# A change to a kernel

A Trainium2 kernel in Tile for eight cores. Each change is traced through the code before it is run; then its result is given, and at the end why.

## The inputs

From the reference program:

~~~python
D_MODEL = 1024
BATCH = 1
SEQ = 256
DEPTH = 1
SB_HEADS = 8
SB_HEAD_DIM = 64
SB_WIDTH = SB_HEADS * SB_HEAD_DIM
DIFF_HEADS = 4
DIFF_HEAD_DIM = 64
DIFF_V_DIM = 2 * DIFF_HEAD_DIM
DIFF_QK_WIDTH = DIFF_HEADS * 2 * DIFF_HEAD_DIM
DIFF_V_WIDTH = DIFF_HEADS * DIFF_V_DIM
N_BRANCHES = 2
IN_WIDTH = 3 * SB_WIDTH + 2 * DIFF_QK_WIDTH + DIFF_V_WIDTH + N_BRANCHES * D_MODEL
Q_BLOCK = 128
N_EXPERTS = 32
TOP_K = 4
D_EXPERT = D_MODEL
SWIGLU_LIMIT = 7.0
SWIGLU_ALPHA = 1.702
RMS_EPS = 1e-6
N_MOD = 6
kernel_name = 'hybrid_sb_diffattn_moe_block'
_drawn_inputs = setup_float32
def setup_float32(seed: int = 0) -> dict:
    key = jax.random.key(0)
    ks = jax.random.split(key, 24)
    D = D_MODEL
    L = DEPTH
    def nrm(k, shape, std):
        return jax.random.normal(k, shape, jnp.float32) * std
    return {
        'x': nrm(ks[0], (BATCH, SEQ, D), 1.0),
        'c': nrm(ks[1], (BATCH, D), 1.0),
        'w_mod': nrm(ks[2], (L, D, N_MOD * D), 0.5 * D ** -0.5),
        'b_mod': nrm(ks[3], (L, N_MOD * D), 0.01),
        'g_pre_mix': 1.0 + nrm(ks[4], (L, D), 0.05),
        'g_post_mix': 1.0 + nrm(ks[5], (L, D), 0.05),
        'w_in': nrm(ks[6], (L, D, IN_WIDTH), D ** -0.5),
        'lambda_q1': nrm(ks[7], (L, DIFF_HEAD_DIM), 0.1),
        'lambda_k1': nrm(ks[8], (L, DIFF_HEAD_DIM), 0.1),
        'lambda_q2': nrm(ks[9], (L, DIFF_HEAD_DIM), 0.1),
        'lambda_k2': nrm(ks[10], (L, DIFF_HEAD_DIM), 0.1),
        'g_subln': 1.0 + nrm(ks[11], (L, DIFF_V_DIM), 0.05),
        'w_branch_sb': nrm(ks[12], (L, SB_WIDTH, D), SB_WIDTH ** -0.5),
        'w_branch_diff': nrm(ks[13], (L, DIFF_V_WIDTH, D), DIFF_V_WIDTH ** -0.5),
        'w_out': nrm(ks[14], (L, D, D), D ** -0.5),
        'g_pre_ffn': 1.0 + nrm(ks[15], (L, D), 0.05),
        'g_post_ffn': 1.0 + nrm(ks[16], (L, D), 0.05),
        'w_router': nrm(ks[17], (L, D, N_EXPERTS), D ** -0.5),
        'b_router': nrm(ks[18], (L, N_EXPERTS), 0.01),
        'w_gate_up': nrm(ks[19], (L, N_EXPERTS, D, 2 * D_EXPERT), D ** -0.5),
        'b_gate_up': nrm(ks[20], (L, N_EXPERTS, 2 * D_EXPERT), 0.01),
        'w_down': nrm(ks[21], (L, N_EXPERTS, D_EXPERT, D), D_EXPERT ** -0.5),
        'b_down': nrm(ks[22], (L, N_EXPERTS, D), 0.01),
    }
def setup_float32(seed=0):
    import zlib
    import numpy as np
    out = dict(_drawn_inputs(seed))
    spreads = {}
    factors = {'lambda_k1': 200.0,
     'lambda_q2': 8.0,
     'lambda_k2': 8.0,
     'g_post_ffn': 4.062,
     'b_router': 2.814,
     'b_gate_up': 8.0,
     'b_down': 8.0,
     'lambda_q1': 64.0}
    for name, (base, spread) in spreads.items():
        noise = np.random.default_rng([zlib.crc32(name.encode()), seed]).standard_normal(out[name].shape)
        drawn = base * np.exp(spread * noise) if base else spread * noise
        out[name] = __import__('jax').numpy.asarray(drawn.astype(out[name].dtype))
    for name, factor in factors.items():
        out[name] = (out[name] * factor).astype(out[name].dtype)
    return out
def setup_inputs():
    return {k: jnp.asarray(v).astype(jnp.bfloat16) for k, v in setup_float32(0).items()}
~~~

## The kernel

This version passes the check below.

~~~python
import math
from contextlib import ExitStack
import concourse.bass as bass
from concourse import mybir
BF = mybir.dt.bfloat16
F32 = mybir.dt.float32
F16 = mybir.dt.float16
I32 = mybir.dt.int32
ACTF = mybir.ActivationFunctionType
ALU = mybir.AluOpType
AX = mybir.AxisListType
ET = mybir.EngineType
AXES = ("core_a", "core_b", "hbm")
GROUPS = [list(range(8))]
NEG = -1.0e30
EPS = 1e-6
LAM_INIT = 0.8 - 0.6 * math.exp(-0.3 * 0)
OUTSTANDING = 4
C = 96
def input_shard_spec():
    return {
        "w_mod": (None, None, AXES),
        "w_branch_sb": (None, None, AXES),
        "w_branch_diff": (None, None, AXES),
        "w_out": (None, AXES, None),
        "w_gate_up": (None, AXES, None, None),
        "b_gate_up": (None, AXES, None),
        "w_down": (None, AXES, None, None),
        "b_down": (None, AXES, None),
    }
def kernel(tc, ins, outs):
    with ExitStack() as st:
        _body(tc, ins, outs[0], st)
def _body(tc, ins, out, st):
    nc = tc.nc
    v, s, g, pe, sy = nc.vector, nc.scalar, nc.gpsimd, nc.tensor, nc.sync
    pid = nc.partition_id(engines=[ET.SP, ET.DVE, ET.Pool])
    hd = pid // 2
    qb = pid % 2
    wp = st.enter_context(tc.sbuf_pool(name="weights", bufs=3))
    cp = st.enter_context(tc.sbuf_pool(name="const", bufs=1))
    early_cm = tc.sbuf_pool(name="early", bufs=1)
    ep = early_cm.__enter__()
    early1_cm = tc.sbuf_pool(name="early1", bufs=1)
    ep1 = early1_cm.__enter__()
    psa_cm = tc.psum_pool(name="psa", bufs=1)
    pa = psa_cm.__enter__()
    def ps(name, dtype=F32, shape=(128, 512)):
        return pa.tile(list(shape), dtype, name=name, tag="ps", bufs=6)
    modall = ep.tile([128, 8, 6], F32, name="modall")
    yall = cp.tile([128, 8, 256], F16, name="yall")
    mixr = cp.tile([128, 8, 256], F16, name="mixr")
    h2all = cp.tile([128, 4, 2, 256], F16, name="h2all")
    comb = cp.tile([128, 2, 32], F32, name="comb")
    finr = mixr
    outall = yall[:].bitcast(BF)
    x1 = cp.tile([128, 256], F32, name="x1")
    cc = st.enter_context(tc.collective(
        replica_groups=GROUPS, sems=13,
        shared_outs=[t[:] for t in (modall, yall, mixr, h2all, comb)]))
    st.enter_context(tc.manual_schedule())
    def xchg(i, dst, src, **kw):
        inc = cc.remote_dma_broadcast_einops(dst, src, remote_sem=cc.sems[i], **kw)
        cc.wait_inc(cc.sems[i], inc, acquire=[dst])
    A2A = dict(rearrange="R (S a) j c -> S (R a) j c", sizes=dict(a=16))
    GAT = dict(repeat="R (j a) c -> S (R a) j c", sizes=dict(a=16))
    hist = []
    def stream(dst, src, n=1.0):
        d = sy.dma_start(out=dst, in_=src)
        left, i = OUTSTANDING - n, len(hist) - 1
        while i >= 0 and left - hist[i][1] > -1e-6:
            left -= hist[i][1]
            i -= 1
        if i >= 0:
            tc.add_manual_dep(
                d.ins, hist[i][0].ins.name,
                mybir.DependencyInfo(mybir.DependencyClass.Sync, mybir.DependencyReason.DATA),
                reason="weight stream depth")
        hist.append((d, n))
    crow = ep1.tile([8, 128], BF, name="crow")
    s.dma_start(out=crow[:], in_=ins["c"][0].rearrange("(k p) -> k p", p=128))
    s.preload_act_table_set("natural_log_exp_and_others")
    xt = ep1.tile([128, 2, 1024], BF, name="xt")
    wm = ep1.tile([128, 8, 768], BF, name="wm")
    xv = ins["x"][0].rearrange("(b p) d -> p b d", p=128)
    wmv = ins["w_mod"][0].rearrange("(k p) f -> p k f", p=128)
    wi = ins["w_in"][0].rearrange("(k p) f -> p k f", p=128)
    stream(xt[:, 0, :], xv[:, 0, :])
    stream(xt[:, 1, :], xv[:, 1, :])
    for i in range(4):
        stream(wm[:, 2 * i:2 * i + 2, :], wmv[:, 2 * i:2 * i + 2, :])
    wqk = ep.tile([128, 8, 128], BF, name="wqk")
    wqd = ep.tile([128, 8, 128], BF, name="wqd")
    wkd = ep.tile([128, 8, 128], BF, name="wkd")
    wv = ep.tile([128, 8, 192], BF, name="wv")
    wgt = ep.tile([128, 8, 256], BF, name="wgt")
    stream(wqd[:], wi[:, :, bass.ds(hd * 128 + 1536, 128)])
    stream(wkd[:], wi[:, :, bass.ds(hd * 128 + 2048, 128)])
    stream(wqk[:, :, 0:64], wi[:, :, bass.ds(pid * 64, 64)])
    stream(wqk[:, :, 64:128], wi[:, :, bass.ds(pid * 64 + 512, 64)])
    stream(wv[:, :, 0:64], wi[:, :, bass.ds(pid * 64 + 1024, 64)])
    stream(wv[:, :, 64:192], wi[:, :, bass.ds(hd * 128 + 2560, 128)])
    stream(wgt[:, :, 0:128], wi[:, :, bass.ds(pid * 128 + 3072, 128)])
    stream(wgt[:, :, 128:256], wi[:, :, bass.ds(pid * 128 + 4096, 128)])
    xown = ep.tile([128, 256], BF, name="xown")
    wbs = ep.tile([128, 8, 128], BF, name="wbs")
    stream(wbs[0:64], ins["w_branch_sb"][0].rearrange("(h p) f -> p h f", p=64))
    wbd = ep.tile([128, 4, 128], BF, name="wbd")
    stream(wbd[:], ins["w_branch_diff"][0].rearrange("(h p) f -> p h f", p=128))
    wo = ep.tile([128, 1024], BF, name="wo")
    stream(wo[:], ins["w_out"][0])
    gus, dns = [], []
    def load_gate_up(e):
        gu = wp.tile([128, 2, 8, 1024], BF, name="gu")
        src = ins["w_gate_up"][0, e].rearrange("(k p) (t h f) -> p h k t f", p=128, t=2, h=2)
        for h in range(2):
            for k in range(8):
                stream(gu[:, h, k, :].rearrange("p (t f) -> p t f", t=2), src[:, h, k])
        gus.append(gu)
    def load_down(e, pieces=()):
        dn = wp.tile([128, 8, 1024], BF, name="dn")
        sd = ins["w_down"][0, e].rearrange("(k p) f -> p k f", p=128)
        if pieces:
            for c, n, ks in pieces:
                k = 0
                for w in ks:
                    stream(dn[:, k:k + w, c:c + n], sd[:, k:k + w, c:c + n], w * n / 1024)
                    k += w
        else:
            for k in range(8):
                stream(dn[:, k, :], sd[:, k, :])
        dns.append(dn)
    load_gate_up(0)
    load_down(0)
    load_gate_up(1)
    load_gate_up(2)
    kmp = ep.tile([128, 256], F32, name="kmp")
    kidx = cp.tile([128, 3 * C], F16, name="kidx")
    pidx = ep1.tile([128, 2], I32, name="pidx")
    fidx = x1[:, 128:256].bitcast(I32)
    g.iota(kmp[:], [[1, 256]], base=0, channel_multiplier=-1, allow_small_or_imprecise_dtypes=True)
    g.iota(kidx[:], [[1, 3 * C]], base=1, channel_multiplier=0, allow_small_or_imprecise_dtypes=True)
    g.iota(pidx[:], [[0, 2]], base=0, channel_multiplier=1)
    g.iota(fidx, [[1, 128]], base=0, channel_multiplier=0)
    rows = ep1.tile([80, 128], BF, name="rows")
    rs = 0
    for nm, n in (("g_pre_mix", 8), ("g_post_mix", 8), ("g_pre_ffn", 8), ("g_post_ffn", 8), ("b_mod", 48)):
        g.dma_start(out=rows[rs:rs + n, :], in_=ins[nm][0].rearrange("(k p) -> k p", p=128))
        rs += n
    brow = ep.tile([64, 128], BF, name="brow")
    lamv = ep.tile([1, 4, 64], BF, name="lamv")
    gsub = ep.tile([1, 128], BF, name="gsub")
    wr = ep.tile([128, 8, 32], BF, name="wr")
    brt = ep.tile([32, 32], BF, name="brt")
    for i, nm in enumerate(("lambda_q1", "lambda_q2", "lambda_k1", "lambda_k2")):
        g.dma_start(out=lamv[:, i, :], in_=ins[nm][:, :])
    g.dma_start(out=gsub[:], in_=ins["g_subln"][:, :])
    g.dma_start(out=brow[:], in_=ins["b_gate_up"][0].rearrange("e (m p) -> (e m) p", p=128))
    id16 = cp.tile([128, 128], F16, name="id16")
    idbf = ep.tile([128, 128], BF, name="idbf")
    id32 = cp.tile([128, 128], F32, name="id32")
    k128 = kmp[:, 0:128]
    stab = ep1.tile([128, 16], F32, name="stab")
    for i in range(8):
        v.memset(stab[:, i:i + 1], 2.0 ** (-2.0 * (i // 2 + 1)))
        v.memset(stab[:, 8 + i:9 + i], 128.0 * (i % 2))
    nones = ep.tile([128, 128], F16, name="nones")
    v.memset(nones[:], -1.0)
    place = cp.tile([128, 48], F16, name="place")
    v.memset(place[:], 0.0)
    ones16 = cp.tile([128, 128], F16, name="ones16")
    v.memset(ones16[:], 1.0)
    gs8 = ep.tile([128, 128], F32, name="gs8")
    v.memset(gs8[0:1, :], 1.0)
    v.tensor_scalar(idbf[:], k128, 0.0, None, ALU.is_equal)
    v.tensor_scalar(id16[:], k128, 0.0, None, ALU.is_equal)
    v.tensor_scalar(id32[:], k128, 0.0, None, ALU.is_equal)
    sl = ep.tile([128, 2], F32, name="sl")
    v.tensor_copy(sl[:, 0:1], stab[:, bass.ds(pid, 1)])
    v.tensor_copy(sl[:, 1:2], stab[:, bass.ds(pid + 8, 1)])
    hT = ep.tile([128, 8, 256], F16, name="hT")
    ss = ep.tile([128, 2], F32, name="ss")
    rx = ep.tile([128, 2], F32, name="rx")
    epst = cp.tile([128, 1], F32, name="epst")
    v.memset(epst[:], EPS)
    xn = xt[:].bitcast(F16)
    pxt0 = pa.tile([128, 4, 2, 128], F16, name="pxt0", tag="big0", bufs=1)
    pxt1 = pa.tile([128, 4, 2, 128], F16, name="pxt1", tag="big1", bufs=1)
    pxt = [pxt0, pxt1]
    def rstd(dst, mean):
        s.activation(dst, mean, ACTF.Ln, bias=epst[:])
        s.activation(dst, dst, ACTF.Exp, scale=-0.5)
    pcr = ps("pcr", BF, (128, 8))
    pe.transpose(pcr[:], crow[:], idbf[0:8, 0:8])
    ca = ep1.tile([128, 8], F32, name="ca")
    cv = ep1.tile([128, 8], F32, name="cv")
    ca16 = ep1.tile([128, 8, 2], F16, name="ca16")
    v.tensor_copy(cv[:], pcr[:])
    s.activation(ca[:], cv[:], ACTF.Exp, scale=-1.0)
    jk = hT[:].rearrange("p k t -> p (k t)")
    s.activation(jk[:, 0:1024], xt[:, 0, :], ACTF.Square, scale=1.0 / 32, accum_out=ss[:, 0:1])
    v.tensor_scalar(ca[:], ca[:], 1.0, None, ALU.add)
    v.reciprocal(ca[:], ca[:])
    v.tensor_tensor(ca[:], ca[:], cv[:], ALU.mult)
    v.tensor_copy(ca16[:, :, 0], ca[:])
    v.tensor_tensor(ca16[:, :, 1], ca[:], ca16[:, :, 0], ALU.subtract)
    v.scalar_tensor_tensor(jk[:, 1024:2048], xt[:, 1, :], 1.0 / 1024, xt[:, 1, :], ALU.mult, ALU.mult, accum_out=ss[:, 1:2])
    rstd(rx[:, 0:1], ss[:, 0:1])
    v.tensor_scalar(xn[:, 0, :], xt[:, 0, :], rx[:, 0:1], None, ALU.mult)
    rstd(rx[:, 1:2], ss[:, 1:2])
    v.tensor_scalar(xn[:, 1, :], xt[:, 1, :], rx[:, 1:2], None, ALU.mult)
    for b in range(2):
        for k in range(8):
            pe.transpose(pxt[k % 2][:, k // 2, b, :], xn[:, b, 128 * k:128 * k + 128], id16[:])
    ntri = ep.tile([128, 128], F16, name="ntri")
    v.tensor_scalar(ntri[:], k128, 0.0, -1.0, ALU.is_le, ALU.mult)
    smask = ep.tile([128, 128], BF, name="smask")
    v.tensor_scalar(smask[:], k128, 0.0, NEG, ALU.is_le, ALU.mult)
    tri = cp.tile([128, 128], F16, name="tri")
    v.tensor_scalar(tri[:], k128, 0.0, None, ALU.is_ge)
    v.tensor_scalar(kmp[:], kmp[:], sl[:, 1:2], NEG, ALU.is_gt, ALU.mult)
    dbias = ep.tile([128, 256], BF, name="dbias")
    v.scalar_tensor_tensor(dbias[:], kidx[:, 0:256], sl[:, 0:1], kmp[:], ALU.mult, ALU.add)
    v.tensor_scalar(pidx[:, 0:1], pidx[:, 0:1], 31, None, ALU.bitwise_and)
    v.tensor_scalar(pidx[:, 1:2], pidx[:, 1:2], 15, None, ALU.bitwise_and)
    v.tensor_scalar(fidx, fidx, 31, None, ALU.bitwise_and)
    pmod = ps("pmod", F32, (128, 6, 2))
    for k in range(8):
        for m in range(6):
            pe.matmul(pmod[:, m, :], wm[:, k, 128 * m:128 * m + 128], ca16[:, k, :],
                      start=(k == 0 and m == 0), stop=(k == 7), skip_group_check=True)
    modmine = ep1.tile([128, 6], F32, name="modmine")
    v.tensor_reduce(modmine[:], pmod[:], AX.X, ALU.add)
    xchg(0, modall[:], modmine[:], repeat="R p f -> S p R f")
    xov = ins["x"][0].rearrange("(b t) d -> b t d", b=2)
    for q in range(4):
        g.dma_start(out=xown[32 * q:32 * q + 32, :], in_=xov[:, bass.ds(pid * 16, 16), 256 * q:256 * q + 256])
    g.dma_start(out=wr[:], in_=ins["w_router"][0].rearrange("(k p) e -> p k e", p=128))
    g.dma_start(out=brt[:], in_=ins["b_router"][:, :].to_broadcast([32, 32]))
    bdn = cp.tile([C + 4, 1024], BF, name="bdn")
    g.dma_start(out=bdn[C:C + 4, :], in_=ins["b_down"][0])
    prow = ps("prow", BF, (128, 80))
    pe.transpose(prow[:, 0:80], rows[:], idbf[0:80, 0:80])
    warm = ps("warm")
    for i in range(36):
        pe.matmul(warm[:, 0:128], nones[:], nones[:], start=True, stop=True)
    vecs = cp.tile([128, 80], F32, name="vecs")
    v.tensor_copy(vecs[:], prow[:, 0:80])
    pm = ep.tile([128, 2], F32, name="pm")
    bones = cp.tile([128, 128], F32, name="bones")
    g.tensor_copy(pm[:], pidx[:])
    g.tensor_copy(bones[:], fidx)
    iota16 = kidx[:, 0:C]
    modf = cp.tile([128, 48], F32, name="modf")
    v.tensor_tensor(modf[:], modall[:].rearrange("p r f -> p (r f)"), vecs[:, 32:80], ALU.add)
    a1 = ep.tile([128, 8], F32, name="a1")
    v.scalar_tensor_tensor(a1[:], modf[:, 8:16], 1.0, vecs[:, 0:8], ALU.add, ALU.mult)
    for k in range(8):
        o = hT[:, k, :].rearrange("p (b t) -> p b t", b=2)
        if k % 2 == 0:
            v.tensor_scalar(o, pxt[0][:, k // 2], a1[:, k:k + 1], modf[:, k:k + 1], ALU.mult, ALU.add)
        else:
            s.activation(o, pxt[1][:, k // 2], ACTF.Identity, scale=a1[:, k:k + 1], bias=modf[:, k:k + 1])
    early1_cm.__exit__(None, None, None)
    early2_cm = tc.sbuf_pool(name="early2", bufs=1, reuse_waits="tile")
    ep2 = early2_cm.__enter__()
    lp = x1[0:1, 0:128].rearrange("p (i f) -> p i f", i=2)
    v.tensor_tensor(lp, lamv[:, 0:2, :], lamv[:, 2:4, :], ALU.mult)
    ls = ep.tile([1, 2], F32, name="ls")
    v.tensor_reduce(ls[:], lp, AX.X, ALU.add)
    s.activation(ls[:], ls[:], ACTF.Exp)
    v.scalar_tensor_tensor(ls[:, 0:1], ls[:, 1:2], -LAM_INIT, ls[:, 0:1], ALU.add, ALU.subtract)
    pqd = ps("pqd")
    pkd = ps("pkd")
    pqk = ps("pqk")
    for k in range(8):
        pe.matmul(pqd[:, 0:256], wqd[:, k, :], hT[:, k, :], start=(k == 0), stop=(k == 7))
    qdT = ep2.tile([128, 128], F16, name="qdT")
    v.tensor_scalar(qdT[:], pqd[:, bass.ds(qb * 128, 128)], 0.125, None, ALU.mult)
    for k in range(8):
        pe.matmul(pkd[:, 0:256], wkd[:, k, :], hT[:, k, :], start=(k == 0), stop=(k == 7))
    kdT = ep2.tile([128, 256], F16, name="kdT")
    s.copy(kdT[:], pkd[:, 0:256])
    for k in range(8):
        pe.matmul(pqk[:, 0:256], wqk[:, k, :], hT[:, k, :], start=(k == 0), stop=(k == 7))
    qT = ep2.tile([64, 256], F16, name="qT")
    kT = ep2.tile([64, 256], F16, name="kT")
    v.tensor_scalar(qT[:], pqk[0:64, 0:256], 0.125, None, ALU.mult)
    s.copy(kT[:], pqk[64:128, 0:256])
    prow2 = pa.tile([128, 64], BF, name="prow2", tag="big0", bufs=1)
    pe.transpose(prow2[:], brow[:], idbf[0:64, 0:64])
    pls = pa.tile([128, 256], F32, name="pls", tag="big1", bufs=1)
    pe.matmul(pls[:, 0:1], gs8[0:1, :], ls[:, 0:1], start=True, stop=True)
    pe.matmul(pls[:, 128:256], ones16[0:1, :], gsub[:], start=True, stop=True)
    zd0 = ps("zd0")
    zd1 = ps("zd1")
    zd = [zd0, zd1]
    for b in range(2):
        pe.matmul(zd[b][:, 0:256], qdT[64 * b:64 * b + 64, :], kdT[64 * b:64 * b + 64, :], start=True, stop=False)
    for b in range(2):
        pe.matmul(zd[b][:, 0:256], idbf[:], dbias[:], start=False, stop=True)
    z0 = ps("z0")
    z1 = ps("z1")
    pe.matmul(z0[:, 0:256], kT[:, 0:128], qT[:, 0:256], start=True, stop=False, skip_group_check=True)
    pe.matmul(z1[:, 0:128], kT[:, 128:256], qT[:, 128:256], start=True, stop=False, skip_group_check=True)
    pe.matmul(z0[:, 0:128], idbf[:], smask[:], start=False, stop=False, skip_group_check=True)
    pe.matmul(z1[:, 0:128], idbf[:], smask[:], start=False, stop=False, skip_group_check=True)
    mx = ep2.tile([128, 2], F32, name="mx")
    ssum = ep2.tile([128, 2], F32, name="ssum")
    pr = ep2.tile([128, 2, 256], F32, name="pr")
    for b in range(2):
        v.tensor_reduce(mx[:, b:b + 1], zd[b][:, 0:256], AX.X, ALU.max, negate=True)
    g.tensor_copy(wbs[64:128], wbs[0:64])
    bgu = cp.tile([128, 64], F32, name="bgu")
    nlam = ep2.tile([128, 1], F32, name="nlam")
    v.tensor_copy(nlam[:], pls[:, 0:1])
    v.tensor_scalar(gs8[:], pls[:, 128:256], 1.0 - LAM_INIT, None, ALU.mult)
    v.tensor_copy(bgu[:], prow2[:])
    v.tensor_scalar(bones[:], bones[:], pm[:, 0:1], 1.0 / 1024, ALU.is_equal, ALU.mult)
    v.tensor_scalar(place[:, 16:32], kidx[:, 0:16], 1.0, pm[:, 1:2], ALU.subtract, ALU.is_equal)
    for b in range(2):
        s.activation(pr[:, b, :], zd[b][:, 0:256], ACTF.Exp, bias=mx[:, b:b + 1], accum_out=ssum[:, b:b + 1])
    ab = ep2.tile([128, 384], F32, name="ab")
    s.activation(ab[:, 0:256], z0[:, 0:256], ACTF.Abs)
    s.activation(ab[:, 256:384], z1[:, 0:128], ACTF.Abs)
    s.activation(ab[:], ab[:], ACTF.Exp, scale=-1.0)
    s.activation(ab[:], ab[:], ACTF.Ln, bias=1.0)
    vs = ep2.tile([128, 2, 192], F16, name="vs")
    pv0 = ps("pv0")
    pv1 = ps("pv1")
    pv = [pv0, pv1]
    for b in range(2):
        for k in range(8):
            pe.matmul(pv[b][:, 0:192], hT[:, k, 128 * b:128 * b + 128], wv[:, k, :], start=(k == 0), stop=(k == 7))
    v.reciprocal(ssum[:], ssum[:])
    v.tensor_tensor(ssum[:, 1:2], ssum[:, 1:2], nlam[:], ALU.mult)
    v.tensor_scalar(pr[:, 1, :], pr[:, 1, :], ssum[:, 1:2], None, ALU.mult)
    wd = ep2.tile([128, 256], F16, name="wd")
    v.scalar_tensor_tensor(wd[:], pr[:, 0, :], ssum[:, 0:1], pr[:, 1, :], ALU.mult, ALU.add)
    v.tensor_copy(vs[:, 0, :], pv[0][:, 0:192])
    pg0 = ps("pg0")
    pg1 = ps("pg1")
    pg = [pg0, pg1]
    gq = []
    def gates(n):
        for _ in range(n):
            i, k = divmod(len(gq), 8)
            pe.matmul(pg[i][:, 0:256], wgt[:, k, 128 * i:128 * i + 128], hT[:, k, :], start=(k == 0), stop=(k == 7))
            gq.append(0)
    pwt = pa.tile([128, 2, 128], F16, name="pwt", tag="big0", bufs=1)
    for k in range(2):
        pe.transpose(pwt[:, k, :], wd[:, 128 * k:128 * k + 128], id16[:])
    wdT = ep2.tile([128, 2, 128], F16, name="wdT")
    v.tensor_copy(wdT[:], pwt[:])
    s.copy(vs[:, 1, :], pv[1][:, 0:192])
    sp = ep2.tile([128, 384], F16, name="sp")
    v.scalar_tensor_tensor(sp[:, 0:256], z0[:, 0:256], 0.0, ab[:, 0:256], ALU.max, ALU.add)
    v.scalar_tensor_tensor(sp[:, 256:384], z1[:, 0:128], 0.0, ab[:, 256:384], ALU.max, ALU.add)
    gates(1)
    pod = pa.tile([128, 128], F32, name="pod", tag="big1", bufs=1)
    for k in range(2):
        pe.matmul(pod[:], wdT[:, k, :], vs[:, k, 64:192], start=(k == 0), stop=(k == 1))
    gates(1)
    pe.matmul(z0[:, 0:256], ntri[:], sp[:, 0:256], start=False, stop=False, skip_group_check=True)
    pe.matmul(z0[:, 128:256], nones[:], sp[:, 256:384], start=False, stop=True, skip_group_check=True)
    pe.matmul(z1[:, 0:128], ntri[:], sp[:, 256:384], start=False, stop=True, skip_group_check=True)
    os_ = ep2.tile([128, 1], F32, name="os_")
    yd = ep2.tile([128, 128], F16, name="yd")
    s.activation(yd[:], pod[:], ACTF.Square, scale=128.0 ** -0.5, accum_out=os_[:])
    ro = ep2.tile([128, 1], F32, name="ro")
    rstd(ro[:], os_[:])
    aT = sp
    s.activation(aT[:, 0:256], z0[:, 0:256], ACTF.Exp)
    s.activation(aT[:, 256:384], z1[:, 0:128], ACTF.Exp)
    v.scalar_tensor_tensor(yd[:], pod[:], ro[:], gs8[:], ALU.mult, ALU.mult)
    gates(2)
    pyd = pa.tile([128, 128], F16, name="pyd", tag="big0", bufs=1)
    pe.transpose(pyd[:], yd[:], id16[:])
    pys = ps("pys")
    pe.matmul(pys[0:64, 0:128], vs[:, 0, 0:64], aT[:, 0:128], start=True, stop=True)
    pe.matmul(pys[64:128, 0:128], vs[:, 0, 0:64], aT[:, 128:256], start=True, stop=False)
    pe.matmul(pys[64:128, 0:128], vs[:, 1, 0:64], aT[:, 256:384], start=False, stop=True)
    yt = ep2.tile([128, 256], F16, name="yt")
    v.tensor_copy(yt[:, 0:128], pyd[:])
    s.copy(yt[:, 128:256], pys[:, 0:128])
    xchg(1, yall[:], yt[:], repeat="R p f -> S p R f")
    gates(4)
    gates(8)
    gt = ep2.tile([128, 2, 256], F32, name="gt")
    for i in range(2):
        s.activation(gt[:, i, :], pg[i][:, 0:256], ACTF.Abs)
        s.activation(gt[:, i, :], gt[:, i, :], ACTF.Exp, scale=-1.0)
        s.activation(gt[:, i, :], gt[:, i, :], ACTF.Ln, bias=1.0)
    gv = ep2.tile([128, 3, 8], F32, name="gv")
    v.tensor_tensor(gv[:, 0, :], modf[:, 16:24], vecs[:, 8:16], ALU.mult)
    v.scalar_tensor_tensor(gv[:, 1, :], modf[:, 32:40], 1.0, vecs[:, 16:24], ALU.add, ALU.mult)
    v.tensor_tensor(gv[:, 2, :], modf[:, 40:48], vecs[:, 24:32], ALU.mult)
    def spread(pool, name, src):
        srcv = src.rearrange("p (q h) -> p h q", h=2)
        t = pool.tile([128, 256], F32, name=name)
        ex = t[:].rearrange("p (h q r) -> p h q r", h=2, q=4)
        v.tensor_copy(ex, srcv.unsqueeze(3).to_broadcast([128, 2, 4, 32]))
        def rest():
            p = ps("p" + name)
            for h in range(2):
                pe.matmul(p[:, 128 * h:128 * h + 128], t[:, 128 * h:128 * h + 128], id32[:], start=True, stop=True)
            s.copy(t[:], p[:, 0:256])
        return t, rest
    gmT, gm_rest = spread(ep2, "gmT", gv[:, 0, :])
    for i in range(2):
        v.scalar_tensor_tensor(gt[:, i, :], pg[i][:, 0:256], 0.0, gt[:, i, :], ALU.min, ALU.subtract)
        s.activation(gt[:, i, :], gt[:, i, :], ACTF.Exp)
    gm_rest()
    a2T, a2_rest = spread(ep2, "a2T", gv[:, 1, :])
    sfT, sf_rest = spread(ep2, "sfT", modf[:, 24:32])
    gfT, gf_rest = spread(cp, "gfT", gv[:, 2, :])
    wr32 = kmp[:].rearrange("p (k e) -> p k e", k=8)
    g.tensor_copy(wr32, wr[:])
    sfb = ep2.tile([128, 8, 32], F32, name="sfb")
    g.tensor_copy(sfb[:], modf[:, 24:32].unsqueeze(2).to_broadcast([128, 8, 32]))
    pbs0 = ps("pbs0")
    pbs1 = ps("pbs1")
    pbs = [pbs0, pbs1]
    for h in range(8):
        for b in range(2):
            pe.matmul(pbs[b][:, 0:128], wbs[64 * b:64 * b + 64, h, :], yall[64 * b:64 * b + 64, h, 128:256],
                      start=(h == 0), stop=(h == 7))
    pbd = ps("pbd")
    for h in range(4):
        pe.matmul(pbd[:, 0:256].rearrange("p (b t) -> p b t", b=2), wbd[:, h, :], yall[:, 2 * h:2 * h + 2, 0:128],
                  start=(h == 0), stop=(h == 3))
    for b in range(2):
        v.tensor_tensor(gt[:, 0, 128 * b:128 * b + 128], pbs[b][:, 0:128], gt[:, 0, 128 * b:128 * b + 128], ALU.mult)
    v.tensor_tensor(gt[:, 1, :], pbd[:, 0:256], gt[:, 1, :], ALU.mult)
    mg = ep2.tile([128, 256], F16, name="mg")
    v.tensor_tensor(mg[:], gt[:, 0, :], gt[:, 1, :], ALU.add)
    mixp = hT[:].rearrange("p k t -> p (k t)").rearrange("p (q b c) -> p q b c", q=4, b=2)
    for h in range(2):
        for b in range(2):
            pm_ = ps("pmx%d%d" % (b, h))
            pe.matmul(pm_[:], mg[:, 128 * b:128 * b + 128], wo[:, 512 * h:512 * h + 512], start=True, stop=True)
            eng = v.tensor_copy if b == 0 else s.copy
            eng(mixp[:, 2 * h:2 * h + 2, b, :], pm_[:].rearrange("p (q c) -> p q c", q=2))
        xchg((2, 8)[h], mixr[:, 4 * h:4 * h + 4], mixp[:, 2 * h:2 * h + 2].rearrange("p q b c -> p (q b) c"), **A2A)
    a2_rest()
    sf_rest()
    plc = ps("plc", F32, (32, 32))
    for k in range(8):
        pe.matmul(plc[:], sfb[:, k, :], wr32[:, k, :], start=(k == 0), stop=(k == 7))
    cst = ep2.tile([32, 32], F32, name="cst")
    v.tensor_tensor(cst[:], plc[:], brt[:], ALU.add)
    def fold(recv, p, lo=0, hi=8):
        for q in range(lo // 2, hi // 2):
            for b in range(2):
                pe.matmul(p[32 * q:32 * q + 32], place[:, 16 - 16 * b:48 - 16 * b], recv[:, 2 * q + b, :],
                          start=(b == 0), stop=(b == 1), skip_group_check=True)
    def row_rstd(name, src, pool, ptile, q2):
        a = pool.tile([128, 1], F32, name="a" + name)
        s.activation(q2, src, ACTF.Square, accum_out=a[:])
        pe.matmul(ptile[:, 0:1], bones[:], a[:], start=True, stop=True)
        r = pool.tile([128, 1], F32, name="r" + name)
        rstd(r[:], ptile[:, 0:1])
        return r
    pmix = ps("pmix")
    fold(mixr, pmix[:, 0:256])
    t1 = pr[:, 0, :]
    rm = row_rstd("m", pmix[:, 0:256], ep2, ps("prm", F32, (128, 2)), gt[:, 0, :])
    v.tensor_tensor(t1, pmix[:, 0:256], gmT[:], ALU.mult)
    v.scalar_tensor_tensor(x1[:], t1, rm[:], xown[:], ALU.mult, ALU.add)
    r1 = row_rstd("f", x1[:], ep2, ps("prf", F32, (128, 2)), gt[:, 1, :])
    v.tensor_tensor(t1, x1[:], a2T[:], ALU.mult)
    ph2 = ps("ph2", F32, (128, 2, 128))
    for h in range(2):
        pe.transpose(ph2[:, h, :], t1[:, 128 * h:128 * h + 128], id32[:])
    h2T = pr[:, 1, :].rearrange("p (h t) -> p h t", h=2)
    v.tensor_copy(h2T, ph2[:])
    h216 = ep2.tile([128, 256], F16, name="h216")
    v.scalar_tensor_tensor(h216[:], t1, r1[:], sfT[:], ALU.mult, ALU.add)
    xchg(3, h2all[:].rearrange("p q b c -> p (q b) c"), h216[:], **GAT)
    plg = ps("plg")
    for q in range(4):
        for h in range(2):
            pe.matmul(plg[0:32, 0:32], h2T[:, h, 32 * q:32 * q + 32], wr32[:, 2 * q + h, :],
                      start=(q + h == 0), stop=(q + h == 4))
    lg = ep2.tile([32, 32], F32, name="lg")
    v.scalar_tensor_tensor(lg[:], plg[0:32, 0:32], r1[0:32, :], cst[:], ALU.mult, ALU.add)
    top = ep2.tile([32, 8], F32, name="top")
    v.max(out=top[:], in_=lg[:])
    ex = ep2.tile([32, 32], F32, name="exl")
    v.tensor_scalar(ex[:], lg[:], top[:, 0:1], None, ALU.subtract)
    s.activation(ex[:], ex[:], ACTF.Exp)
    den = ep2.tile([32, 1], F32, name="den")
    v.scalar_tensor_tensor(ex[:], lg[:], top[:, 3:4], ex[:], ALU.is_ge, ALU.mult, accum_out=den[:])
    cmb = ep2.tile([32, 32], F32, name="cmb")
    v.reciprocal(den[:], den[:])
    v.tensor_scalar(cmb[:], ex[:], den[:], None, ALU.mult)
    xchg(4, comb[:], cmb[:], repeat="R (b a) e -> S (R a) b e", sizes=dict(b=2))
    s.preload_act_table(ACTF.Silu)
    gf_rest()
    psa_cm.__exit__(None, None, None)
    early2_cm.__exit__(None, None, None)
    early_cm.__exit__(None, None, None)
    lp_ = st.enter_context(tc.sbuf_pool(name="late", bufs=1, reuse_waits="tile"))
    pb = st.enter_context(tc.psum_pool(name="psb", bufs=1, reuse_waits="tile"))
    def bank(tag, name, shape=(128, 4, 128), dtype=F32):
        return pb.tile(list(shape), dtype, name=name, tag=tag, bufs=2)
    def msp(name, shape=(128, 512), dtype=F32):
        return pb.tile(list(shape), dtype, name=name, tag="ms", bufs=2)
    o16 = lp_.tile([C + 4, 4, 1024], F16, name="o16")
    g.tensor_copy(o16[C:C + 4, 0, :], bdn[C:C + 4, :])
    warm2 = bank("gg", "warm2", (128, 512))
    for i in range(30):
        pe.matmul(warm2[:, 0:128], ones16[:], ones16[:], start=True, stop=True)
    cw = lp_.tile([128, 2, 4], F32, name="cw")
    v.tensor_copy(cw[:], comb[:, :, bass.ds(pid * 4, 4)])
    sel = lp_.tile([128, 2, 4], F16, name="sel")
    v.tensor_scalar(sel[:], cw[:], 0.0, None, ALU.is_gt)
    ppos = msp("ppos", (128, 3, 4))
    pe.matmul(ppos[:, 0:2, :], tri[:], sel[:], start=True, stop=False, skip_group_check=True)
    pe.matmul(ppos[:, 1, :], ones16[:], sel[:, 0, :], start=False, stop=False, skip_group_check=True)
    for b in range(2):
        pe.matmul(ppos[:, 2, :], ones16[:], sel[:, b, :], start=False, stop=(b == 1), skip_group_check=True)
    cws = lp_.tile([128, 2, 4], F32, name="cws")
    v.tensor_scalar(cws[:], cw[:], 1.0 / 1.702, None, ALU.mult)
    idx = lp_.tile([128, 2, 4], F16, name="idx")
    v.tensor_tensor(idx[:], ppos[:, 0:2, :], sel[:], ALU.mult)
    for i in range(18):
        pe.matmul(warm2[:, 0:128], ones16[:], ones16[:], start=True, stop=True)
    P = lp_.tile([128, 2, 4, C], F16, name="P")
    Pw = lp_.tile([128, 2, 4, C + 4], F16, name="Pw")
    hg = lp_.tile([128, 8, 4, C], F16, name="hg")
    PwT = lp_.tile([C + 4, 4, 256], F16, name="PwT")
    fin = lp_.tile([128, 4, 2, 256], F16, name="fin")
    cnt = lp_.tile([128, 5], I32, name="cnt")
    def gather(P_, hg_, n):
        for k in range(8):
            p = bank(("gg", "uu", "dn", "ms")[k % 4], "phg", (128, 512))
            for b in range(2):
                pe.matmul(p[:, 0:n], h2all[:, k // 2, b, 128 * (k % 2):128 * (k % 2) + 128], P_[:, b],
                          start=(b == 0), stop=(b == 1))
            eng = v.tensor_copy if k % 2 == 0 else s.copy
            eng(hg_[:, k], p[:, 0:n])
    for b in range(2):
        v.tensor_tensor(P[:, b], iota16.unsqueeze(1).to_broadcast([128, 4, C]),
                        idx[:, b, :].unsqueeze(2).to_broadcast([128, 4, C]), ALU.is_equal)
    idf = lp_.tile([128, 2, 4], F32, name="idf")
    v.tensor_copy(idf[:], idx[:])
    v.tensor_copy(cnt[:, 0:4], ppos[:, 2, :])
    v.tensor_reduce(cnt[:, 4:5], cnt[:, 0:4], AX.X, ALU.max)
    gather(P[:].rearrange("p b e s -> p b (e s)"), hg[:].rearrange("p k e s -> p k (e s)"), 4 * C)
    def glu(gu, e, h, hv, act, n, gc, uc):
        pg_ = bank("gg", "pg_")
        pu_ = bank("uu", "pu_")
        for k in range(8):
            for m in range(8):
                pe.matmul((pg_ if m < 4 else pu_)[:, m % 4, 0:n], gu[:, h, k, 128 * m:128 * m + 128], hv(k),
                          start=(k == 0 and m % 4 == 0), stop=(k == 7), skip_group_check=True)
        for m in range(4):
            j = 16 * e + 4 * h + m
            v.tensor_scalar(gc[:, m, 0:n], pg_[:, m, 0:n], bgu[:, j:j + 1], 7.0, ALU.add, ALU.min)
            s.activation(uc[:, m, 0:n], pu_[:, m, 0:n], ACTF.Identity, bias=bgu[:, j + 8:j + 9])
        s.activation(gc[:, :, 0:n], gc[:, :, 0:n], ACTF.Silu, scale=1.702)
        v.tensor_scalar(uc[:, :, 0:n], uc[:, :, 0:n], 7.0, -7.0, ALU.min, ALU.max)
        v.scalar_tensor_tensor(act[:, 4 * h:4 * h + 4, 0:n], uc[:, :, 0:n], 1.0, gc[:, :, 0:n], ALU.add, ALU.mult)
    acts, pds = {}, {}
    def gate_up(e, h):
        if h == 0:
            acts[e] = lp_.tile([128, 8, C], F16, name="act", bufs=4)
        gc = lp_.tile([128, 4, C], F16, name="gc", bufs=2)
        uc = lp_.tile([128, 4, C], F16, name="uc", bufs=2)
        glu(gus[e], e, h, lambda k: hg[:, k, e, :], acts[e], C, gc, uc)
    def down(e, tags, lo=0, hi=8):
        if lo == 0:
            pds[e] = [bank(t, "pd", (C, 512)) for t in tags]
        for k in range(lo, hi):
            for h in range(2):
                pe.matmul(pds[e][h][:], acts[e][:, k, :], dns[e][:, k, 512 * h:512 * h + 512], start=(k == 0), stop=(k == 7))
        if hi == 8:
            for h in range(2):
                (v.tensor_copy, s.copy)[h](o16[0:C, e, 512 * h:512 * h + 512], pds[e][h][:])
    def overflow(py):
        t = [lp_.tile(sh, F16, name=nm) for nm, sh in (
            ("Px", [128, 2, C]), ("hx", [128, 8, C]), ("ax", [128, 8, C]), ("gx", [128, C]),
            ("ux", [128, C]), ("ox", [C, 1024]), ("px", [C, 256]))]
        Px, hx, ax, gx, ux, ox, px = t
        dn = dns[1]
        guf = gus[1][:].rearrange("p h k f -> p (h k f)").rearrange("p (k f) -> p k f", k=8)
        most = nc.values_load(cnt[0:1, 4:5], min_val=0, max_val=256)
        with tc.If(most > C):
            with tc.For_i(0, 4) as e:
                sy.dma_start(out=guf, in_=ins["w_gate_up"][0, bass.ds(e, 1)].rearrange("o (k p) f -> p (o k) f", p=128))
                sy.dma_start(out=dn[:], in_=ins["w_down"][0, bass.ds(e, 1)].rearrange("o (k p) f -> p (o k) f", p=128))
                with tc.For_i(C, 3 * C, C) as base:
                    for b in range(2):
                        v.tensor_scalar(Px[:, b, :], kidx[:, bass.ds(base, C)], idf[:, b, bass.ds(e, 1)], None, ALU.is_equal)
                    for k in range(8):
                        p = bank("gg", "phx", (128, C))
                        for b in range(2):
                            pe.matmul(p[:], h2all[:, k // 2, b, 128 * (k % 2):128 * (k % 2) + 128], Px[:, b, :],
                                      start=(b == 0), stop=(b == 1))
                        v.tensor_copy(hx[:, k], p[:])
                    with tc.For_i(0, 8) as m:
                        pgx = bank("gg", "pgx", (128, C))
                        pux = bank("uu", "pux", (128, C))
                        for k in range(8):
                            for t2, p in ((0, pgx), (1, pux)):
                                pe.matmul(p[:], guf[:, k, bass.ds(m * 128 + 1024 * t2, 128)], hx[:, k], start=(k == 0), stop=(k == 7))
                        v.tensor_scalar(gx[:], pgx[:], bgu[:, bass.ds(e * 16 + m, 1)], 7.0, ALU.add, ALU.min)
                        v.tensor_scalar(ux[:], pux[:], bgu[:, bass.ds(e * 16 + m + 8, 1)], 7.0, ALU.add, ALU.min)
                        v.tensor_scalar(ux[:], ux[:], -7.0, 1.0, ALU.max, ALU.add)
                        s.activation(gx[:], gx[:], ACTF.Silu, scale=1.702)
                        v.tensor_tensor(ax[:, bass.ds(m, 1), :].rearrange("p o c -> p (o c)"), ux[:], gx[:], ALU.mult)
                    for h in range(2):
                        pd = bank("gg", "pdx", (C, 512))
                        for k in range(8):
                            pe.matmul(pd[:], ax[:, k, :], dn[:, k, 512 * h:512 * h + 512], start=(k == 0), stop=(k == 7))
                        v.tensor_copy(ox[:, 512 * h:512 * h + 512], pd[:])
                    p = bank("uu", "ppx", (C, 2, 128), F16)
                    for b in range(2):
                        v.tensor_scalar(Px[:, b, :], Px[:, b, :], cws[:, b, bass.ds(e, 1)], None, ALU.mult)
                        pe.transpose(p[:, b, :], Px[:, b, :], id16[:])
                    v.tensor_copy(px[:].rearrange("p (b t) -> p b t", b=2), p[:])
                    for t, b, c, n in py:
                        pe.matmul(t, px[:, 128 * b:128 * b + 128], ox[:, c:c + n], start=False, stop=False, skip_group_check=True)
    gate_up(0, 0)
    gate_up(0, 1)
    gate_up(1, 0)
    down(0, ("dn", "dn"))
    load_gate_up(3)
    even = (2, 2, 2, 2)
    load_down(1)
    load_down(2, ((0, 512, even), (512, 512, even)))
    load_down(3, ((0, 512, even), (512, 256, even), (768, 256, (2, 2, 2, 1, 1))))
    for b in range(2):
        for e in range(4):
            v.tensor_scalar(Pw[:, b, e, 0:C], iota16, idf[:, b, e:e + 1], cws[:, b, e:e + 1], ALU.is_equal, ALU.mult)
        v.tensor_copy(Pw[:, b, 0:2, C:C + 4], cw[:, b, :].unsqueeze(1).to_broadcast([128, 2, 4]))
    gate_up(1, 1)
    for j in range(2):
        n = C if j else C + 4
        p = msp("ppt", (C + 4, 2, 2, 128), F16)
        for ee in range(2):
            for b in range(2):
                pe.transpose(p[0:n, ee, b, :], Pw[:, b, 2 * j + ee, 0:n], id16[:])
        v.tensor_copy(PwT[0:n, 2 * j:2 * j + 2, :].rearrange("p e (b t) -> p e b t", b=2), p[0:n])
    gate_up(2, 0)
    acc = [[bank(("dn", "ms")[i], "py%d%d" % (b, i), (128, 2, 256)) for i in range(2)] for b in range(2)]
    spot = [(0, 0), (1, 0), (1, 1), (0, 1)]
    py = [(acc[b][spot[q][0]][:, spot[q][1], :], b, 256 * q, 256) for q in range(4) for b in range(2)]
    def scatter(e, part=py):
        n = C if e else C + 4
        for t, b, c, w in part:
            pe.matmul(t, PwT[0:n, e, 128 * b:128 * b + 128], o16[0:n, e, c:c + w],
                      start=(e == 0 and c < 512), stop=(e == 3), skip_group_check=True)
    scatter(0)
    gate_up(2, 1)
    gate_up(3, 0)
    gate_up(3, 1)
    down(1, ("gg", "uu"), 0, 3)
    spare = hg[:].rearrange("p k e s -> p (k e s)")
    actS = spare[:, 0:1024].rearrange("p (k t) -> p k t", k=4)
    actT = spare[0:C, 1024:1536].rearrange("p (k f) -> p k f", k=4)
    pat = bank("gg", "pat", (C, 4, 128), F16)
    for k in range(4):
        pe.transpose(pat[:, k, :], acts[3][:, 4 + k, :], id16[:])
    v.tensor_copy(actT, pat[:])
    down(1, ("gg", "uu"), 3, 5)
    for j in range(2):
        p = bank(("uu", "gg")[j], "pas", (128, 2, 256))
        for i in range(2):
            pe.matmul(p[:, i, :], actT[:, 2 * j + i, :], PwT[0:C, 3, :], start=(i == 0), stop=True, skip_group_check=True)
        (v.tensor_copy, s.copy)[j](actS[:, 2 * j:2 * j + 2, :], p[:])
    down(1, ("gg", "uu"), 5, 8)
    def columns(e, c0, n, lo, hi, split, last=8):
        w = n // split
        engs = ((v.tensor_copy, "gg"), (s.copy, "uu"))
        engs = engs if split == 2 else engs[c0 // 512:c0 // 512 + 1]
        if lo == 0:
            pds[e, c0] = [bank(t, "pdc", (C, w)) for _, t in engs]
        p = pds[e, c0]
        for k in range(lo, hi):
            for j in range(split):
                c = c0 + w * j
                pe.matmul(p[j][:], acts[e][:, k, :], dns[e][:, k, c:c + w], start=(k == 0), stop=(k == last - 1))
        if hi == last:
            for j in range(split):
                c = c0 + w * j
                engs[j][0](o16[0:C, e, c:c + w], p[j][:])
    columns(2, 0, 512, 0, 8, 1)
    scatter(1)
    overflow(py)
    s.preload_act_table_set("natural_log_exp_and_others")
    columns(2, 512, 512, 0, 4, 1)
    scatter(2, py[0:4])
    columns(2, 512, 512, 4, 8, 1)
    def send(q0, nq, sem):
        xchg(sem, finr[:, 2 * q0:2 * (q0 + nq)], fin[:, q0:q0 + nq].rearrange("p q b c -> p (q b) c"), **A2A)
    def direct(lo, hi):
        for k in range(lo, hi):
            for t, b, c, w in py[6:8]:
                pe.matmul(t, actS[:, k - 4, 128 * b:128 * b + 128], dns[3][:, k, c:c + w],
                          start=False, stop=(k == 7), skip_group_check=True)
    def collect(q):
        for t, b, c, w in py[2 * q:2 * q + 2]:
            (v.tensor_copy, s.copy)[b](fin[:, q, b, :], t)
    columns(3, 0, 512, 0, 4, 2)
    scatter(2, py[4:8])
    columns(3, 0, 512, 4, 8, 2)
    columns(3, 512, 256, 0, 4, 2)
    scatter(3, py[0:4])
    collect(1)
    collect(0)
    send(0, 2, 5)
    columns(3, 512, 256, 4, 8, 2)
    columns(3, 768, 256, 0, 4, 2, last=4)
    scatter(3, py[4:6])
    collect(2)
    send(2, 1, 6)
    direct(4, 6)
    scatter(3, py[6:8])
    direct(6, 8)
    collect(3)
    send(3, 1, 10)
    warm3 = bank("gg", "warm3", (128, 512))
    for i in range(6):
        pe.matmul(warm3[:], id16[:], fin[:, 0:2].rearrange("p q b c -> p (q b c)")[:, 0:512], start=True, stop=True)
    pf = bank("uu", "pf", (128, 512))
    fold(finr, pf[:, 0:256])
    y = lp_.tile([128, 256], F32, name="y")
    rf = row_rstd("o", pf[:, 0:256], lp_, bank("gg", "prf2", (128, 2)), y[:])
    yg = lp_.tile([128, 256], F32, name="yg")
    v.tensor_tensor(yg[:], pf[:, 0:256], gfT[:], ALU.mult)
    yb = lp_.tile([128, 256], BF, name="yb")
    v.scalar_tensor_tensor(yb[:], yg[:], rf[:], x1[:], ALU.mult, ALU.add)
    ov = out[0].rearrange("(b p) (q c) -> p q b c", p=128, q=4)
    for q in range(4):
        xchg((7, 9, 11, 12)[q], outall[:, 2 * q:2 * q + 2], yb[32 * q:32 * q + 32], **GAT)
    for q in range(4):
        (sy, s)[q % 2].dma_start(out=ov[:, q], in_=outall[:, 2 * q:2 * q + 2])
~~~

## The check

Each version is built for the chip and then run in the instruction-level simulator with its race detector on. The run must end, and the outputs must be finite and agree with the reference within bounds. A version can fail by a data race, a semaphore race, a deadlock, NaN or inf, wrong values, a read of memory that it has not written, or a refusal by the build. The simulator fills memory that was never written with NaN and refuses most reads of bytes that still belong to an earlier tile. Tile gives a tile its slot at its first write; tiles of one tag take their slots in the order in which the code first writes them, while other ready work may be reordered; a deadlock over slots is found when the kernel is built.

## Change 1, to the kernel above

~~~diff
--- before.py
+++ after.py
@@ -686,9 +686,10 @@
             for j in range(split):
                 c = c0 + w * j
                 engs[j][0](o16[0:C, e, c:c + w], p[j][:])
-    columns(2, 0, 512, 0, 8, 1)
+    columns(2, 0, 512, 0, 4, 1)
     scatter(1)
     overflow(py)
+    columns(2, 0, 512, 4, 8, 1)
     s.preload_act_table_set("natural_log_exp_and_others")
     columns(2, 512, 512, 0, 4, 1)
     scatter(2, py[0:4])
~~~

### Trace

1. The diff has one hunk with two edits.
   - `columns(2, 0, 512, 0, 8, 1)` becomes `columns(2, 0, 512, 0, 4, 1)`. It touches `pds[2, 0]`, one PSUM tile of tag "gg", `acts[2]` and `dns[2]`.
   - `columns(2, 0, 512, 4, 8, 1)` is added after `overflow(py)`. It touches the same tile, and it now writes `o16[0:C, 2, 0:512]`.

2. Call arithmetic. In the first call `c0 // 512` is 0, so `engs` is `((v.tensor_copy, "gg"),)` and w = 512. `lo == 0` allocates one (96, 512) F32 tile, 2048 bytes per partition, a whole bank. k runs 0, 1, 2, 3 with start only at k=0, and `stop=(k == last - 1)` is never true. `hi == last` compares 4 with 8, so there is no copy. The second call has lo=4, so `p = pds[e, c0]` finds the stored tile. k runs 4 to 7 with start False, stop comes at 7, and then the copy is issued. The eight products appear once each, with one start and one stop.

3. Can the partial sum lose its accumulate bits in between? By the PSUM page of the Trainium skill, a starting matmul clears bits over the bank of its own output and the quadrants it writes. `scatter(1)` writes the four `acc` tiles in "dn" and "ms" with start False, since e=1. In `overflow`, phx, pgx, pux and pdx start groups, but in other tiles. The pending tile fills its bank and is still live, so none of them can hold that bank. k=4 adds onto k=0..3.

4. Does the group check object to an open group? `columns` does not pass `skip_group_check`. The following lines already leave a "uu" group open: `columns(2, 512, 512, 0, 4, 1)`, `scatter(2, py[0:4])`, `columns(2, 512, 512, 4, 8, 1)`. The new feature is the `tc.If` between the halves. The pending bank is not named inside the If, so no instruction there starts, reads or closes that group. The checker's own code is not printed, which leaves a small doubt.

5. Do the slots run out? "gg" has bufs=2, and the pending tile holds one slot through `overflow`. Inside, each "gg" tile is consumed at once:
   - phx for k=0: two matmuls, then `v.tensor_copy(hx[:, k], p[:])`. k=4 and k=7 are the same.
   - pgx is read by `v.tensor_scalar(gx[:], pgx[:], ...)` in each m trip.
   - pdx for h=0 is copied to `ox` before h=1 is first written.

   No two of them must coexist, so one slot suffices, more slowly. `pux` and `ppx` use "uu", where nothing is pending at that point.

6. Would a strict ring hand the second phx the pending slot and deadlock? The unchanged code settles this. `down(1, ("gg", "uu"), 0, 3)` opens a "gg" tile. `pat` takes the second slot. The `pas` tile for j=1 is a third "gg" tile, first written before `down(1, ("gg", "uu"), 5, 8)` copies the first out. On a ring that would block, since the first tile's finishing matmuls come later on PE. So allocation takes whichever slot is free, here `pat`'s after `v.tensor_copy(actT, pat[:])`. The same holds for phx.

7. Does `overflow` destroy operands that k=4..7 still need? Its loads go to `guf`, a view of `gus[1]`, and to `dns[1]`. The later half reads `acts[2]` and `dns[2]`. Tag "dn" in `wp` has three slots: experts 0, 1 and 2 fill them and expert 3 reuses expert 0's, so `dns[1]` and `dns[2]` are distinct. "act" has bufs=4, one per expert. `down(1, ("gg", "uu"), 5, 8)` has already been written as the last ordinary reader of `dns[1]`. These operands survive a taken branch.

8. Is `o16[0:C, 2, 0:512]` ready for its reader? `scatter(2, py[0:4])` reads columns 0 to 511 for e=2. It follows both the new call and `columns(2, 512, 512, 0, 4, 1)`, so the copy precedes it in program order, and Tile places the Vector to PE wait. `overflow` writes `ox`, not `o16`. Nothing reads that range earlier, because `scatter(1)` uses e=1.

9. Engine neighbours. The copy is on Vector, so the activation-table preload that now follows it is unaffected. Later "gg" requests, from `columns(3, 0, 512, 0, 4, 2)`, come after this copy frees its slot.

10. Weighing. The riskiest new access is the k=4 accumulation into a bank held open across the If and its loops. It closes by `p = pds[e, c0]` with a bank of its own, and by free-slot allocation as shown at the `pas` tile. The remaining doubt is how the builder treats a "gg" slot held across control flow; the `acc` tiles already span it. The forecast is a pass.

Verdict before the run: it passes the check (chance of passing: 88 in 100).

### Result

The version deadlocked.

~~~text
concourse.bass_interp.DeadlockException: Deadlock detected!
Tile phx_1714 (needed by I-1685, BassTileConditionalBlock from kernel.py::589) is waiting for a slot of tag 'gg' of pool 'psb' (bufs=2); only 1 of that tag's slots is held (by pdc_1651), but this control-flow block can't start until as many are free as its body uses.
If the tiles on a line above must be live at the same time, raise bufs= for their tag or give some of them another tag.
Core 0, ins I-1815, InstMatmult from kernel.py::684 deadlocked waiting for instruction I-1685, BassTileConditionalBlock from kernel.py::589 to start in instruction I-1815
Core 0, ins I-1816, InstMatmult from kernel.py::684 deadlocked waiting for instruction I-1815, InstMatmult from kernel.py::684 to start in instruction I-1816
Core 0, ins I-1817, InstMatmult from kernel.py::684 deadlocked waiting for instruction I-1816, InstMatmult from kernel.py::684 to start in instruction I-1817
Core 0, ins I-1819, InstTensorCopy from kernel.py::688 deadlocked waiting for instruction I-1818, InstMatmult from kernel.py::684 to complete in instruction I-1819
Core 0, ins I-1819, InstTensorCopy from kernel.py::688 deadlocked waiting for instruction I-1685, BassTileConditionalBlock from kernel.py::589 to start in instruction I-1819
Core 0, ins I-1820, InstLoadActFuncSet from kernel.py::693 deadlocked waiting for instruction I-1685, BassTileConditionalBlock from kernel.py::589 to start in instruction I-1820
Core 0, ins I-1822, InstMatmult from kernel.py::684 deadlocked waiting for instruction I-1803, InstMatmult from kernel.py::621 to start in instruction I-1822
Core 0, ins I-1823, InstMatmult from kernel.py::684 deadlocked waiting fo
~~~

## Trying a fix

The message says that the conditional block needs slots of tag "gg" for phx_1714, while pdc_1651 holds one of bufs=2 and the block cannot start until as many are free as its body uses. `columns(2, 0, 512, 0, 4, 1)` allocates pdc for `pds[2, 0]`. Its last matmuls and its copy are in `columns(2, 0, 512, 4, 8, 1)`, which the change put after `overflow(py)`. I-1815 and the copy I-1819 wait for block I-1685, and the block waits for their slot: a cycle. The count, likely two, is taken at entry, so reuse inside the body does not help. One repair is to finish pdc before the block. `acc` fills "dn" and "ms" and the body also uses "uu", so retagging pdc is no cure. The message's tail is cut.

~~~diff
--- before.py
+++ after.py
@@ -689,6 +689,6 @@
     columns(2, 0, 512, 0, 4, 1)
     scatter(1)
+    columns(2, 0, 512, 4, 8, 1)
     overflow(py)
-    columns(2, 0, 512, 4, 8, 1)
     s.preload_act_table_set("natural_log_exp_and_others")
     columns(2, 512, 512, 0, 4, 1)
~~~

The split around `scatter(1)` stays, and `v.tensor_copy` into `o16[0:C, 2, 0:512]` now precedes the block, so both "gg" slots can be free at its entry. The "uu" tile of `pas` is copied earlier too. `scatter(1)` writes only the four `acc` banks, so the open bank keeps its sum, as around `scatter(2, py[0:4])`. It needs no second "gg" slot. The small remaining risk is another fault behind the deadlock; a pass is expected. Chance of passing: 96 in 100.

The patched version passed the check.

The run confirms that the build completes and the outputs agree once pdc is finished before the block; it does not test a retag to "uu", and the patched version was not run on a chip. The count of two need not stay a guess: by the message one of the two "gg" slots was held, and the one left free was not enough for the block. The patch cures the fault by removing the cycle. It keeps the split around `scatter(1)` and gives up having the second half after `overflow(py)`.

## Why change 1 failed

Tile schedules an If body as one unit. The message gives the deciding rule: the block cannot start until as many "gg" slots are free as its body uses, so under `tc.manual_schedule()`, as here, a release written after the block comes too late. Before the change, `columns(2, 0, 512, 0, 8, 1)` gave the protection: its copy came before `overflow(py)`, and no unfinished "gg" tile was left at the block.

On a chip. The build stops while the instructions are being ordered, so no program exists and nothing reaches a chip.

The trace in hindsight. Step 5 went wrong: "so one slot suffices, more slowly." It counted tiles inside the body one at a time, as in straight code, and assumed that the block may start with one "gg" slot free and reuse it for each tile in turn.

Step 6 carried a true observation too far. The third "gg" tile of `pas` does show that a free slot is taken, but in straight code; "The same holds for phx" does not follow inside a conditional.

Step 10 closed on "the `acc` tiles already span it". Those tiles use "dn" and "ms", tags that `overflow` never requests, so they say nothing about "gg". Listing the PSUM tags that `overflow` requests ("gg" and "uu" only) beside those held at its call would have shown that the original held no unfinished tile of either, and the changed version held one. The patched version again holds none. That comparison exposes the new risk, though the reservation rule itself is seen in the message. Steps 2 and 3 hold.

To carry over. When a change leaves a tile live across a `tc.If` under `tc.manual_schedule()`, list the tags its body requests and check that the body's full need of them is free at entry, without a release that is written after the block. Free-slot reuse in straight code does not show this.
